# A change to a kernel

A Trainium2 kernel in Tile. Each change is traced through the code before it is run; then its result is given, and at the end why.

## The inputs

From the reference program:

~~~python
D_MODEL = 2048
BATCH = 1
SEQ = 128
DEPTH = 4
DEC_BATCH = 1
DEC_SEQ = 256
PAST_LEN = 128
GRID_W = 64
N_MIXERS = 3
HEAD_DIM = 128
EPS = 1e-6
NEG_INF = -1e30
ROPE_THETA = 10000.0
WIN_HEADS = D_MODEL // HEAD_DIM
WIN_KV_HEADS = WIN_HEADS // 4
WIN_WIDTH = WIN_HEADS * HEAD_DIM
WIN_KV_WIDTH = WIN_KV_HEADS * HEAD_DIM
WINDOW = 128
BLOCK = 128
NAT_HEADS = D_MODEL // HEAD_DIM
NAT_WIDTH = NAT_HEADS * HEAD_DIM
NAT_ROWS = 8
NAT_COLS = 16
NAT_QCOLS = 16
NAT_KCOLS = NAT_QCOLS + NAT_COLS
GMLP_WIDTH = 2 * D_MODEL
GMLP_GROUPS = 16
CHUNK = 128
kernel_name = 'hybrid_diffusion_prefix_step'
_drawn_inputs = setup_inputs
def setup_inputs(seed: int = 0) -> dict:
    key = jax.random.key(seed)
    ks = iter(jax.random.split(key, 32))
    nrm = lambda shape: jax.random.normal(next(ks), shape, jnp.float32)
    n_win, n_nat, n_gm = _n_of_kind(0), _n_of_kind(1), _n_of_kind(2)
    d = D_MODEL
    return {
        'x_prompt': nrm((BATCH, SEQ, d)),
        'x_sample': nrm((DEC_BATCH, DEC_SEQ, d)),
        'cache_win_k': nrm((DEC_BATCH, n_win, PAST_LEN, WIN_KV_HEADS, HEAD_DIM)),
        'cache_win_v': nrm((DEC_BATCH, n_win, PAST_LEN, WIN_KV_HEADS, HEAD_DIM)),
        'cache_nat_k': nrm((DEC_BATCH, n_nat, PAST_LEN, NAT_HEADS, HEAD_DIM)),
        'cache_nat_v': nrm((DEC_BATCH, n_nat, PAST_LEN, NAT_HEADS, HEAD_DIM)),
        'c': nrm((DEC_BATCH, d)),
        'c_ctx': nrm((d,)),
        'norm_g': 1.0 + 0.02 * nrm((DEPTH, d)),
        'w_ada': nrm((DEPTH, d, 3 * d)) * (0.2 * d ** -0.5),
        'b_ada': 0.02 * nrm((DEPTH, 3 * d)),
        'win_w_in': nrm((n_win, d, 2 * WIN_WIDTH + 2 * WIN_KV_WIDTH)) * d ** -0.5,
        'win_q_norm': 1.0 + 0.02 * nrm((n_win, HEAD_DIM)),
        'win_k_norm': 1.0 + 0.02 * nrm((n_win, HEAD_DIM)),
        'win_sink': nrm((n_win, WIN_HEADS)),
        'win_w_out': nrm((n_win, WIN_WIDTH, d)) * WIN_WIDTH ** -0.5,
        'nat_w_in': nrm((n_nat, d, 4 * NAT_WIDTH)) * d ** -0.5,
        'nat_q_norm': 1.0 + 0.02 * nrm((n_nat, HEAD_DIM)),
        'nat_k_norm': 1.0 + 0.02 * nrm((n_nat, HEAD_DIM)),
        'nat_rel_bias': 0.5 * nrm((n_nat, NAT_HEADS, 2 * NAT_ROWS - 1, 2 * NAT_COLS - 1)),
        'nat_w_out': nrm((n_nat, NAT_WIDTH, d)) * NAT_WIDTH ** -0.5,
        'gmlp_w_in': nrm((n_gm, d, 3 * GMLP_WIDTH)) * d ** -0.5,
        'gmlp_ln_g': 1.0 + 0.02 * nrm((n_gm, GMLP_WIDTH)),
        'gmlp_ln_b': 0.02 * nrm((n_gm, GMLP_WIDTH)),
        'gmlp_w_s': nrm((n_gm, GMLP_GROUPS, CHUNK, CHUNK)) * CHUNK ** -0.5,
        'gmlp_b_s': 1.0 + 0.02 * nrm((n_gm, GMLP_GROUPS, CHUNK)),
        'gmlp_w_out': nrm((n_gm, GMLP_WIDTH, d)) * GMLP_WIDTH ** -0.5,
    }
def setup_inputs(seed=0):
    import zlib
    import numpy as np
    out = dict(_drawn_inputs(seed))
    spreads = {}
    factors = {'cache_win_k': 8.0,
     'cache_win_v': 8.0,
     'cache_nat_k': 8.0,
     'cache_nat_v': 8.0,
     'norm_g': 2.816,
     'win_q_norm': 8.0,
     'win_k_norm': 2.699,
     'win_sink': 64.0,
     'win_w_out': 3.019,
     'nat_q_norm': 8.0,
     'nat_k_norm': 2.992,
     'nat_rel_bias': 8.0,
     'nat_w_out': 4.09,
     'gmlp_ln_g': 8.0,
     'gmlp_ln_b': 8.0,
     'gmlp_b_s': 8.0}
    for name, (base, spread) in spreads.items():
        noise = np.random.default_rng([zlib.crc32(name.encode()), seed]).standard_normal(out[name].shape)
        drawn = base * np.exp(spread * noise) if base else spread * noise
        out[name] = __import__('jax').numpy.asarray(drawn.astype(out[name].dtype))
    for name, factor in factors.items():
        out[name] = (out[name] * factor).astype(out[name].dtype)
    return out
~~~

## The kernel

This version passes the check below. Parts that the changes do not touch are left out, as marked.

~~~python
import heapq
import re
from itertools import chain
import concourse.bass as bass
import concourse.tile as tile
from concourse import mybir
from concourse.masks import make_identity
F32 = mybir.dt.float32
F32R = mybir.dt.float32r
BF16 = mybir.dt.bfloat16
AF = mybir.ActivationFunctionType
ALU = mybir.AluOpType
AX = mybir.AxisListType
P = 128
T = 384
D = 2048
EPS = 1e-6
NEG = -1e30
NR, NH, NL = 4, 3, 3
# ... lines 20 to 32 stand in the diff
    return bass.AP(ap.tensor, ap.offset, a)
class _Eng:
    def __init__(self, rec, name):
        self._r, self._n = rec, name
    def __getattr__(self, op):
        return lambda *a, **k: self._r.add(self._n, op, a, k)
class Rec:
    GRAIN = 8
    OUTS = ("out", "accum_out")
    def __init__(self, nc):
# ... lines 43 to 45 left out
        self.wr, self.rd, self.bank, self.tiles, self.main = {}, {}, {}, {}, None
        self.side, self.chunk = None, []
    @staticmethod
    def span(ap):
        if not hasattr(ap, "tensor"):
            ap = ap[:, :]
        name = re.match(r"[A-Za-z]+\d*", ap.tensor.name).group()
# ... lines 53 to 65 stand in the diff
        for s in ap.shape[1:]:
            n *= s
        return n
    def cost(self, e, op, a, k):
        n = self.cols(a[0] if a else k["out"])
        if e == "tensor":
            if op == "transpose":
                d = 84 if a[0].dtype == F32R else 109
            elif "tile_position" in k:
                d = 135
            elif a[2].dtype == F32R:
# ... lines 77 to 80 left out
        if e == "vector":
# ... lines 82 to 86 left out
            elif op == "scalar_tensor_tensor":
                d = n / 0.96 + (129 if hasattr(k["scalar"], "ap") else 70)
            elif op == "tensor_scalar":
# ... lines 90 to 93 left out
        if e == "scalar":
# ... lines 95 to 97 left out
            d += 95 if "accum_out" in k else 0
# ... lines 99 to 107 left out
    def add(self, e, op, a, k):
        i = len(self.ops)
        w = [k[x] for x in self.OUTS if x in k] + ([a[0]] if a else [])
        r = [v for x, v in k.items() if x not in self.OUTS] + list(a[1:])
# ... lines 112 to 137 stand in the diff
                    for x in self.rd.get((s[0], g), ()):
                        (order if self.ops[x][0] == e else data).add(x)
                if s[0][:2] == "bk" and e == "tensor":
                    x = self.bank.get(s[0])
                    if x is not None:
                        order.add(x)
                    self.bank[s[0]] = i
        if e == "tensor" and any(s and s[0] in ("hH", "hL") for s in r):
            if self.main is not None:
                order.add(self.main)
            self.main = i
            self.side = None
        elif e == "tensor" and (op == "transpose" or a[2].dtype == F32R):
            if self.side is None:
                self.side = i
            elif self.side != i:
                order.add(i - 1)
        else:
            self.side = None
        self.ops.append((e, op, a, k))
# ... lines 158 to 168 stand in the diff
            self.dep, self.dur, self.lat, self.eng, self.load = [], [], [], [], []
        order -= data
        self.dep.append([(x, True) for x in data] + [(x, False) for x in order])
        d, l = self.cost(e, op, a, k)
        self.dur.append(d)
        self.lat.append(l)
        self.eng.append("tensor vector scalar gpsimd sync".split().index(e))
        self.load.append(self.dma_bytes(a) / 395.0 if op == "dma_start" else 0)
    SEM = 45
    def join(self):
        for i, c in enumerate(self.chunk):
            if c != i:
                have = set(x for x, _ in self.dep[c])
# ... lines 182 to 191 left out
    def in_order(self, land=1500):
        n = len(self.ops)
        free, dma = [0.0] * 5, 0.0
        start, done = [0.0] * n, [0.0] * n
        for i in range(n):
# ... lines 197 to 200 left out
            if self.load[i]:
                dma = max(dma, t + 700) + self.load[i]
                done[i] = max(dma + land, t + self.lat[i])
# ... lines 204 to 206 left out
    def due(self, start):
        n = len(self.ops)
        late = [1e12] * n
        for i in range(n - 1, -1, -1):
            if self.eng[i] == 0:
                late[i] = start[i]
            for x, data in self.dep[i]:
                v = late[i] - (self.lat[x] + self.load[x] + self.SEM if data else 0)
                if v < late[x]:
                    late[x] = v
        return late
    MARGIN = 250
    def schedule(self, late, land=4000):
        n = len(self.ops)
        succ, left = [[] for _ in range(n)], [0] * n
        for i in range(n):
            left[i] = len(self.dep[i])
            for x, _ in self.dep[i]:
                succ[x].append(i)
        start, done = [0.0] * n, [0.0] * n
        free, dma = [0.0] * 5, 0.0
        wait, ready = [[] for _ in range(5)], [[] for _ in range(5)]
        key = [(float(i) if self.chunk[i] == i else -1.0) if self.eng[i] == 0 else late[i] for i in range(n)]
# ... lines 230 to 233 left out
        while count < n:
            best, be = None, None
            for e in range(5):
                if ready[e]:
                    t = free[e]
                elif wait[e]:
# ... lines 240 to 242 left out
                if best is None or t < best:
                    best, be = t, e
            e, t = be, best
            while wait[e] and wait[e][0][0] <= t:
# ... lines 247 to 249 left out
            if e in (1, 2) and wait[e]:
                end, hold = t + self.dur[i], None
                for est, j in wait[e]:
                    if est < end and late[j] < end and late[j] < late[i] and (hold is None or est < hold):
                        hold = est
                if hold is not None:
# ... lines 256 to 260 left out
            if self.load[i]:
                dma = max(dma, t + 700) + self.load[i]
                done[i] = max(dma + land, t + self.lat[i])
# ... lines 264 to 281 left out
class Net:
    def __init__(self, tc, pool, psum, dram, a):
        self.tc, self.nc, self.a = tc, Rec(tc.nc), a
        self.pe_t = self.dve_t = self.act_t = self.slot_t = 0.0
        self.lr = {}
        def t(name, cols, dt=F32):
            return pool.tile([P, cols], dt, name=name, tag=name)
        self.pool, self.seq = pool, 0
        self.hH, self.hL = t("hH", 16 * T, F32R), t("hL", 16 * T, F32R)
        self.pm, self.px = list(range(NPAIR)), []
        self.xt = [None] * NXP
# ... lines 293 to 303 stand in the diff
        self.mask = t("mask", 256, F32R)
        self.sel = t("sel", 4)
        self.spad = t("spad", 64)
        self.sT = t("sT", 32)
        self.normg = t("normg", 64)
        self.bada = t("bada", 192)
# ... lines 310 to 323 stand in the diff
        self.xs = dram.tile([P, 16 * T], F32, name="xs", tag="xs")
        self.misc = []
        self.headq, self.heads, self.head_gap = [], [], 99
        self.heads_done = 0
        self.convq, self.conv_limit, self.conv_done, self.burst = [], 0, 0, 1
        self.ada_half, self.ada_wait, self.ada_hold = -1, 0, False
# ... lines 330 to 337 left out
    def dma(self, out, in_):
        self.nc.sync.dma_start(out, in_)
    def _v(self, cost):
        self.dve_t = max(self.dve_t, self.slot_t) + cost
    def mm(self, out, lhsT, rhs, start, stop, **kw):
        self.pe_t += max(self._n(rhs) * (4 if rhs.dtype == F32 else 1), 128) / 2400 + 0.003
# ... lines 344 to 348 left out
    def tr(self, out, in_):
        self.pe_t += 0.084
        self.nc.tensor.transpose(out, in_, self.ident)
    def vtt(self, out, in0, in1, op):
        self._v(self._n(out) / 960 + 0.07)
        self.nc.vector.tensor_tensor(out=out, in0=in0, in1=in1, op=op)
    def vts(self, out, in0, s1, s2, op0, op1=None):
        self._v(self._n(out) / 1920 + 0.13)
        if op1 is None:
# ... lines 358 to 363 left out
    def vttr(self, out, in0, in1, op0, op1, scalar, acc):
        self._v(self._n(out) / 960 + 0.13)
        self.nc.vector.tensor_tensor_reduce(out=out, in0=in0, in1=in1, op0=op0, op1=op1, scale=1.0,
                                            scalar=scalar, accum_out=acc)
# ... lines 368 to 373 left out
    def act(self, out, in_, f=AF.Copy, **kw):
        self.act_t = max(self.act_t, self.slot_t) + self._n(in_) / 1190 + (0.25 if kw else 0.1)
        self.nc.scalar.activation(out, in_, f, **kw)
    def ev(self, out, in_):
        if self.act_t <= self.dve_t:
# ... lines 379 to 381 left out
    def split(self, h, l, src):
        self.act(h, src)
        self.vtt(l, src, h.bitcast(F32), ALU.subtract)
# ... lines 385 to 387 left out
    def new(self, tag, cols, dt=F32):
        self.seq += 1
        return self.pool.tile([P, cols], dt, name=f"{tag}_{self.seq}", tag=tag)
    def palloc(self, pref="m", dt=F32):
        for p in ((self.px, self.pm) if pref == "x" else (self.pm, self.px)):
            if p:
                i = p.pop(0)
                return i, self.new(f"pair{i}", 1536, dt)
        raise RuntimeError("no pair free")
    def prel(self, pr):
        i = pr[0]
        (self.pm if i < NPAIR else self.px).append(i)
    def scratch(self):
        a, b, c, d = (self.new(n, 896) for n in ("Pt", "PH", "PTH", "PLT"))
# ... lines 402 to 407 left out
    def stat(self):
        self.st_i = (self.st_i + 1) % len(self.st)
        return self.st[self.st_i]
    def gbank(self):
# ... lines 412 to 414 left out
        return self.bk[self.gl[self.g_i]]
    def abank(self):
        self.a_i = (self.a_i + 1) % len(self.al)
        return self.bk[self.al[self.a_i]]
    def banks(self, g, a):
        self.gl, self.al, self.g_i, self.a_i = g, a, -1, -1
    def start_stream(self, units):
        self.units = units
        self.idx, cnt = [], {"w": 0, "a": 0}
        for k, _ in units:
            k = "a" if k == "a" else "w"
            self.idx.append(cnt[k])
            cnt[k] += 1
        self.at = {q: [i for i, (k, _) in enumerate(units) if k == q] for q in "war"}
        self.freed, self.a_used = [False] * cnt["w"], 0
        self.at_a, self.a_last = {}, {}
        self.prepped = 0
# ... lines 432 to 440 stand in the diff
        while self.nd <= n and self.nd < len(self.units):
            k, m = self.units[self.nd][0], self.idx[self.nd]
            if k != "a" and m >= NR and not self.freed[m - NR]:
                break
            if k == "a":
# ... lines 446 to 449 left out
                self.at_a[self.nd] = self.new(tag, cols)
            self.dma(self.slot(self.nd), self.units[self.nd][1])
            self.nd += 1
    def prep(self, upto):
        while self.prepped <= upto and self.prepped < len(self.at["w"]):
# ... lines 455 to 461 left out
            self.lr[w] = self.dve_t
# ... lines 463 to 467 left out
    def take(self, pd=PD):
# ... lines 469 to 471 left out
        self.slot_t = self.pe_t
# ... lines 473 to 476 left out
        self.pe_t = max(self.pe_t, self.lr[w])
# ... lines 478 to 494 left out
    def bg(self):
        self.step_r()
        self.step_heads()
# ... lines 498 to 504 stand in the diff
                next(g)
            except StopIteration:
                self.misc.remove(g)
    def spawn(self, g):
# ... lines 509 to 512 left out
        self.misc.append(g)
    def step_heads(self):
# ... lines 515 to 521 left out
        if self.headq and self.head_gap >= HEAD_GAP[self.ada_layer] and self.headq[0][0]():
            g = self.headq.pop(0)[1]()
            next(g)
            self.heads.append(g)
            self.head_gap = 0
    def step_conv(self, burst=0):
        n, burst = 0, burst or self.burst
        while self.convq and n < burst and self.conv_done < self.conv_limit:
# ... lines 530 to 537 left out
    def force(self, what, cond):
        n = 0
        while not cond():
# ... lines 541 to 547 left out
    def dve_chunks(l):
        return 16 - 2 * len(PE_ADA[l]) - (2 * len(MAIN_CP) if l == 1 else 0)
    def ada_plan(self):
        self.aseq = []
        segs = [(0, 2)] + [(l, p) for l in (1, 2, 3) for p in range(3)]
        for s, (l, p) in enumerate(segs):
# ... lines 554 to 568 stand in the diff
        if half != self.ada_half:
            self.ada_half = half
# ... lines 571 to 599 stand in the diff
            self.ada_one()
    def mod(self, l, p, cond, c):
        col = cond * 48 + p * 16 + c
        return self.ada[l % 2][:, col:col + 1]
    def make_A(self, l, c0=0, n=16):
        ada = self.ada[l % 2].rearrange("p (c m) -> p c m", c=2)
        av = self.Av[l % 2].rearrange("p (c m) -> p c m", c=2)
        g = _bcast(self.normg[:, l * 16 + c0:l * 16 + c0 + n], 1, 2)
        self.vstt(av[:, :, c0:c0 + n], ada[:, :, 16 + c0:16 + c0 + n], 1.0, g, ALU.add, ALU.mult)
    def setup(self):
# ... lines 610 to 612 left out
        self.dma(craw, a["cT"])
        for i in range(NXP):
            self.xt[i] = self.new(f"pair{NPAIR + i}", 1536)
            self.dma(self.xt[i], a["xT"][:, i * 1536:(i + 1) * 1536])
# ... lines 617 to 622 left out
        self.vstt(th, th, 1.0, craw, ALU.add, ALU.mult)
        self.vts(self.sT, th, 0.5, None, ALU.mult)
        self.pad_s()
        nc.scalar.dma_start(self.normg, a["normg"])
        nc.scalar.dma_start(self.bada, a["bada"])
# ... lines 628 to 631 left out
    def setup2(self, step):
        crow, rtmp = self.cbc, self.aux
        if step == 0:
            self.dma(crow[0:2, :], self.a["crow"])
            self.dma(self.sink, bass.AP(self.a["sink"].tensor, 0, [[0, P], [1, 32]]))
            self.act(self.identR, self.ident)
        elif step < 3:
            r = crow[0:2, (step - 1) * 1024:step * 1024]
            self.act(rtmp[0:2, :1024], r, AF.Tanh, scale=0.5)
            self.vstt(rtmp[0:2, :1024], rtmp[0:2, :1024], 1.0, r, ALU.add, ALU.mult)
            self.vts(r, rtmp[0:2, :1024], 0.5, None, ALU.mult)
        elif step == 3:
            self.dma(self.srow, crow[0:2, :])
    def ssq(self, b, last):
        if b == 0:
            self.act(self.S, self.xc(b), AF.Square)
        else:
            self.sq = self.sqs[b % 2]
            self.act(self.sq, self.xc(b), AF.Square)
            if not last:
                self.vtt(self.S, self.S, self.sq, ALU.add)
    def rstd1(self, bank):
        st, st2 = self.stat(), self.stat()
        for n, src in enumerate((self.S, self.sq)):
# ... lines 656 to 658 left out
        self.vts(st[:, :3], bank[:, :3], 1.0 / D, EPS, ALU.mult, ALU.add)
        self.pow(st2[:, :3], st[:, :3])
        self.rst = st2
    def rstd2(self, bank):
        for t in range(3):
            d = self.diag[:, t * P:(t + 1) * P]
            self.vts(d, self.ident, self.rst[:, t:t + 1], None, ALU.mult)
# ... lines 666 to 686 left out
        self.ada_hold = True
# ... lines 688 to 744 left out
    def x_load(self, l, b):
        i = NPAIR + b // 4
        if b % 4 == 0:
            self.force("xpair", lambda: i in self.px)
            self.px.remove(i)
            self.xt[b // 4] = self.new(f"pair{i}", 1536)
        src = self.a["xT"] if l == 0 else self.xs
        self.dma(self.xc(b), src[:, b * T:(b + 1) * T])
    def w_out(self, l, parts, pairs):
        last = l == 3
        lag = []
        def store(b):
            self.dma((self.a["y"] if last else self.xs)[:, b * T:(b + 1) * T], self.xc(b))
# ... lines 758 to 764 left out
        banks = self.bk[4:6]
# ... lines 766 to 773 left out
        for p in range(parts):
            self.force("conv", lambda: self.conv_done >= 8 * p + 8)
            self.burst = 1
            if p == parts - 1:
                for i in pairs:
                    self.prel(i)
                assert len(self.pm) == NPAIR, self.pm
                self.scratch()
            for b in range(16):
# ... lines 783 to 788 left out
                for cond, lo, hi in ((0, 0, P), (1, P, T)):
                    xs = self.xc(b)[:, lo:hi]
                    self.vstt(xs, bank[:, lo:hi], self.mod(l, 2, cond, b), xs, ALU.mult, ALU.add)
                if p == parts - 1:
                    lag.append(b)
                if p == parts - 1 and b >= 12:
                    self.ada_hold = True
                if b < 15 or p < parts - 1:
                    self.bg()
                if p == parts - 1 and not last:
                    if b == 14:
                        units(0, CUT[0])
                    for n, cp in enumerate(PE_ADA[l + 1][:-2]):
                        if b == WO_AT[n]:
                            self.pe_ada_mm(self.bk[5])
                        elif b == WO_AT[n] + 1:
                            self.pe_ada_out(l + 1, cp, self.bk[5])
            self.conv_limit = max(self.conv_limit, 8 * p + 24)
        flush()
        if not last:
            units(CUT[0], CUT[1])
            self.rstd1(self.bk[7])
            units(CUT[1], CUT[2])
            self.rstd2(self.bk[6])
            units(CUT[2], 16)
            store(15)
            def outs(c):
                self.pe_ada_out(l + 1, PE_ADA[l + 1][c - 2], banks[c])
                if c == 0:
                    self.act(self.arow, banks[1][:, :256])
# ... lines 819 to 825 stand in the diff
        xv = X.rearrange("p (h a b f) -> p h a b f", h=4, a=2, b=2)
        tv = tmp.rearrange("p (h a b f) -> p h a b f", h=4, a=2, b=2)
        sv = S.rearrange("p (a b f) -> p a b f", a=2, b=2)
        for b in range(2):
            self.vtt(tv[:, :, :, b, :], xv[:, :, :, 1 - b, :], _bcast(sv[:, :, b, :], 1, 4), ALU.mult)
        x3 = X.rearrange("p (h d) -> p h d", h=4)
        self.vtt(x3, x3, _bcast(C, 1, 4), ALU.mult)
        self.vtt(X, X, tmp, ALU.add)
        self.prel(ti)
    def evac3(self, bk3, pr):
        for t in range(3):
            self.act(pr[:, t * 512:(t + 1) * 512], bk3[t])
    def k_gen(self, kind, li, grp, pi):
        pr = pi[1]
        st, st2, st3 = self.stat(), self.stat(), self.stat()
        yield
        self.squares(pr, st, 0, 6)
        yield
        self.squares(pr, st, 6, 12)
        yield
        self.vts(st2, st, 1.0 / P, EPS, ALU.mult, ALU.add)
        self.pow(st3, st2)
        yield
        for t in range(3):
            if t == 0 or kind == "nat":
                for h in range(4):
                    o = slice(t * 512 + h * P, t * 512 + h * P + P)
                    self.vstt(pr[:, o], pr[:, o], st3[:, t * 4 + h:t * 4 + h + 1], self.gk, ALU.mult, ALU.mult)
            else:
                X = pr[:, t * 512:(t + 1) * 512]
                self.rope(X, self.aux[:, 512 + (t - 1) * P:512 + t * P], self.aux[:, 768 + (t - 1) * P:768 + t * P])
                for h in range(4):
                    o = slice(t * 512 + h * P, t * 512 + h * P + P)
                    self.vts(pr[:, o], pr[:, o], st3[:, t * 4 + h:t * 4 + h + 1], None, ALU.mult)
            if t == 0:
# ... lines 861 to 863 left out
                self.dma(dst[:, n:n + 512], pr[:, :512])
            else:
                yield
        if kind == "win":
            c3 = pr[:, :512].rearrange("p (h d) -> p h d", h=4)
            self.vtt(c3, c3, _bcast(self.gq, 1, 4), ALU.mult)
            self.ck = self.new("ck", 1024, F32R)
# ... lines 871 to 873 left out
        for m in range(3):
            bank = self.abank()
            for i in range(4):
# ... lines 877 to 881 left out
                self.tr(bank[:, i * P:(i + 1) * P], pr[:, t * 512 + h * P:t * 512 + h * P + P])
# ... lines 883 to 885 left out
            elif m < 2:
                part = [d.rearrange("p (h x) -> p h x", h=4)[:, 2 * m:2 * m + 2, :256] for d in (dH, dL)]
                self.split(*part, bank.rearrange("p (h x) -> p h x", h=2))
            else:
                self.split(self.ck[:, :512], self.ck[:, 512:], bank)
# ... lines 891 to 893 left out
    def v_block(self, bk3, kind, li, grp):
        lo, hi, ri = self.palloc("m", F32R), self.palloc("m", F32R), self.palloc("x")
# ... lines 896 to 909 left out
    def q_gen(self, kind, li, grp, pi):
        pr = pi[1]
        st, st2, st3 = self.stat(), self.stat(), grp["cq"]
# ... lines 913 to 929 left out
    def head(self, kind, li, h, grp, kvg, zz):
# ... lines 931 to 935 left out
        bank, pr = self.abank(), grp["q"][1]
# ... lines 937 to 977 left out
        for t, lo, hi, src in seg:
# ... lines 979 to 990 left out
        for t, lo, hi, _ in seg:
# ... lines 992 to 1005 left out
        for lo, hi, b in ((0, 512, b0), (512, 896, b1[:, :T])):
# ... lines 1007 to 1042 left out
    def cache_gen(self, kind, n, grp):
        pi = self.palloc("x")
        pr = pi[1]
# ... lines 1046 to 1049 left out
        if kind == "win":
            kh, kl = (k[1].rearrange("p (h x) -> p h x", h=4)[:, :, 256:] for k in grp["k"])
            self.split(kh, kl, pr[:, :512].rearrange("p (h x) -> p h x", h=4))
        else:
            self.ck = self.new("ck", 1024, F32R)
            self.split(self.ck[:, :512], self.ck[:, 512:], pr[:, :512])
        self.cv = self.new("cv", 1024, F32R)
        self.split(self.cv[:, :512], self.cv[:, 512:], pr[:, 512:1024])
        self.prel(pi)
        grp["cache"] = True
    def tables_load(self, kind, li):
# ... lines 1061 to 1063 left out
        g = lambda t, o: self.dma(t, bass.AP(a["gvec"].tensor, o, [[0, P], [1, P]]))
        self.dma(t[:, 512:768], a["masks"][:, 0:256] if kind == "win" else a["masks"][:, 256:512])
        if kind == "win":
            g(self.gk, li * 512 + 256)
            g(self.gq, li * 512)
            for i, (tab, off) in enumerate((("rcos", 0), ("rsin", 128), ("rcos", 256), ("rsin", 384))):
                self.dma(self.aux[:, i * 256:(i + 1) * 256], a[tab])
# ... lines 1071 to 1078 left out
    def tables(self, kind):
        t = self.tb[1]
        self.act(self.mask, t[:, 512:768])
        if kind == "win":
            for i in range(4):
                v = self.aux[:, i * 256:(i + 1) * 256].rearrange("p (t d) -> p t d", t=2)
                self.vtt(v, v, _bcast(t[:, i * P:(i + 1) * P], 1, 2), ALU.mult)
        self.prel(self.tb)
    def attn_layer(self, l, kind, li):
# ... lines 1088 to 1099 left out
        def queue(grp, kvg):
            for i in range(4):
# ... lines 1102 to 1110 left out
                self.headq.append((ready, lambda h=h: self.head(kind, li, h, grp, kvg, self.zz)))
        def load():
            self.tables_load(kind, li)
        grps = [{"n": g, "cq": self.cqs[g]} for g in range(4)]
        if kind == "win":
# ... lines 1116 to 1121 stand in the diff
                self.v_block(bks[1], kind, li, kvg)
                self.spawn(self.gate_gen())
                z0 = 4
# ... lines 1125 to 1158 left out
        self.ada_need(l, 2)
        self.w_out(l, 2, self.zp)
        assert not self.heads and not self.headq and len(self.pm) == NPAIR, (self.heads, self.pm)
# ... lines 1162 to 1173 stand in the diff
            self.dma(lnb, bass.AP(a["lnb"].tensor, nb * 512, [[0, P], [1, 512]]))
        def loads2(nb):
            self.dma(wsb, a["wsT"][:, nb * 256:(nb + 1) * 256])
            self.dma(bsb, bass.AP(a["bs"].tensor, nb * 256, [[0, P], [1, 256]]))
        for nb in range(8):
# ... lines 1179 to 1184 stand in the diff
                nc.vector.bn_stats(bnv[:, t, nb, :], pr[:, t * 512:(t + 1) * 512])
            if nb == 0:
                loads(0)
                loads2(0)
            self.bg()
        st, st2 = self.stat(), self.stat()
        for t in range(3):
            nc.vector.bn_aggr(self.mv[:, 2 * t:2 * t + 2], bnv[:, t])
        self.vts(st[:, :3], self.mv.rearrange("p (t s) -> p s t", s=2)[:, 1, :], EPS, None, ALU.add)
        self.pow(st2[:, :3], st[:, :3])
        def norm_gen(nb):
            pr = vp[nb][1]
            for t in range(3):
                v = pr[:, t * 512:(t + 1) * 512]
                self.vts(v, v, self.mv[:, 2 * t:2 * t + 1], st2[:, t:t + 1], ALU.subtract, ALU.mult)
                self.vtt(v, v, lng, ALU.mult)
                self.vtt(v, v, lnb, ALU.add)
                yield
            if nb < 7:
                loads(nb + 1)
        def mix_gen(cb, ub, zb):
            nb, r = cb // 4, cb % 4
            pr = vp[nb][1]
            bank = self.abank()
            gi = r // 2
            for t in range(3):
                self.mm(bank[:, t * P:(t + 1) * P], pr[:, t * 512 + r * P:t * 512 + (r + 1) * P],
                        wsb[:, gi * P:(gi + 1) * P], True, True)
            t1 = t1t[:, (cb % 2) * T:(cb % 2 + 1) * T]
            tv = t1.rearrange("p (t i) -> p t i", t=3)
            self.vtt(tv, bank[:, :T].rearrange("p (t i) -> p t i", t=3), _bcast(bsb[:, gi * P:(gi + 1) * P], 1, 3), ALU.add)
            if r == 3:
# ... lines 1217 to 1225 stand in the diff
                loads2(nb + 1)
        ut, zt, t1t = self.new("Pt", 896), self.new("PH", 896), self.new("PLT", 896)
        ubs = [ut[:, :T], ut[:, T:2 * T]]
        zbs = [zt[:, :T], zt[:, T:2 * T]]
        for cb in range(32):
            ub, zb = ubs[cb % 2], zbs[cb % 2]
            if cb == 0:
                self.spawn(norm_gen(0))
            blocks = iter(self.a_blocks(2, True) if cb == 31 else chain(self.a_blocks(1), self.a_blocks(1)))
# ... lines 1235 to 1239 left out
            self.vstt(zb, zb, 1.0, bank[:, :T], ALU.add, ALU.mult)
            self.spawn(mix_gen(cb, ub, zb))
            if cb % 4 == 1 and cb < 28:
                self.spawn(norm_gen(cb // 4 + 1))
# ... lines 1244 to 1246 left out
        self.ada_need(l, 2)
        self.w_out(l, 4, gp)
        assert len(self.pm) == NPAIR, self.pm
    def pe_ada_unit(self, bank, u, i, r):
        pad = self.spad.rearrange("p (k m) -> p k m", k=2)
        for j in range(2):
            kc = 2 * u + j
            w = self.sT[:, 2 * kc:2 * kc + 2] if u else pad[:, j, :]
            for part in range(2):
                g = 2 * j + part
                self.pe_t -= 0.32
                self.mm(bank[32 * g:32 * g + (2 if u else 32), :256], w, r[:, j * 512 + part * 256:j * 512 + part * 256 + 256],
# ... lines 1259 to 1266 left out
    def pe_ada_out(self, l, cp, small):
        for k in range(2):
            self.mm(small[:, 256 + k * 4:260 + k * 4], self.arow[:, k * P:(k + 1) * P], self.sel, True, True)
        out = self.ada[l % 2].rearrange("p (c a k) -> p c a k", c=2, a=3)[:, :, 0:2, 2 * cp:2 * cp + 2]
        bb = self.bada[:, l * 48:l * 48 + 48].rearrange("p (a k) -> p a k", a=3)[:, 0:2, 2 * cp:2 * cp + 2]
        for cond in range(2):
            self.vtt(out[:, cond], small[:, 256:264].rearrange("p (k a c) -> p c a k", c=2, a=2)[:, cond], bb, ALU.add)
        self.make_A(l, 2 * cp, 2)
    def step_r(self):
        if self.r_done:
            cp, pi = self.r_done
            self.pe_ada_out(self.ada_layer + 1, cp, self.bk[self.r_bank])
            self.prel(pi)
            self.r_done = self.r_bank = None
        while self.pos < len(self.units) and self.units[self.pos][0] == "r":
# ... lines 1282 to 1286 left out
            bank = self.bk[self.r_bank]
# ... lines 1288 to 1293 left out
    def startup(self):
        kb, vb, sb = self.bk[0:3], self.bk[3:6], self.bk[6:8]
# ... lines 1296 to 1328 left out
        for cp in range(9):
# ... lines 1330 to 1332 left out
            def between(u):
                if cp == 0 and u == 3:
                    self.rstd1(sb[1])
                elif cp == 0 and u == 5:
# ... lines 1337 to 1340 left out
                elif u == 5:
# ... lines 1342 to 1344 left out
                elif u == 7:
# ... lines 1346 to 1371 left out
        self.px = list(range(NPAIR, NPAIR + NXP))
        return kb, vb
    def gate_gen(self):
        for h in range(4):
# ... lines 1376 to 1378 left out
            self.vstt(z, th, 1.0, z, ALU.add, ALU.mult)
# ... lines 1380 to 1382 left out
    def plan(self):
        a, u = self.a, []
        self.r_cps, late, ends = list(MAIN_CP), [], []
        def out(l, o):
            r = []
            for b in range(16):
                r.append(("w", o[b]))
                if l < 3:
                    for n, cp in enumerate(PE_ADA[l + 1]):
                        if cp < 6 and b == WO_AT[n]:
                            r += [("a", a["w_ada0"][l + 1, cp, j]) for j in range(8)]
                    if b == 14:
                        t = [("a", a["w_ada0"][l + 1, cp, j]) for cp in (6, 7) for j in range(8)]
# ... lines 1396 to 1403 stand in the diff
                li = l // 3
                B = lambda nb: [a["win_B"][li, nb, k] for k in range(8)]
                k, v, q = B(4), B(5), [B(i) for i in range(4)]
                z = [[a["win_Z%d" % li][p, b] for p in range(2)] for b in range(16 if li else 12)]
                if l == 0:
# ... lines 1409 to 1412 left out
                    u.append(("w", a["win_G"][7]))
# ... lines 1414 to 1416 left out
                for g in range(4):
# ... lines 1418 to 1421 left out
                    at.append(len(u))
                    u += [("w", s) for s in zs]
                for g in reversed(range(len(MAIN_CP) if l == 0 else 0)):
                    for j in reversed(range(8)):
                        u.insert(at[g] + R_AT[j], ("r", a["w_ada0"][1, MAIN_CP[g], j]))
                u += [("w", a["win_O"][li, 0, b]) for b in range(16)] + out(l, a["win_O"][li, 1])
            elif l == 1:
                B = lambda nb: [a["nat_B"][nb, k] for k in range(8)]
# ... lines 1430 to 1434 left out
            else:
                u += [("w", a["gm_V"][nb, k]) for nb in range(8) for k in range(8)]
                for cb in range(31):
                    u += [("w", a["gm_U"][p, cb]) for p in range(2)]
                    u += [("w", a["gm_Z"][p, cb]) for p in range(2)]
                u += [("w", a[n][p, 31]) for p in range(2) for n in ("gm_U", "gm_Z")]
                u += [("w", a["gm_O"][p, b]) for p in range(3) for b in range(16)] + out(l, a["gm_O"][3])
            ends.append(len(u))
        for end, t in reversed(list(zip(ends, late))):
# ... lines 1444 to 1446 left out
    def run(self):
        self.ada_layer = 0
        self.plan()
        self.setup()
# ... lines 1451 to 1457 stand in the diff
            elif l == 1:
                self.attn_layer(l, "nat", 0)
            else:
# ... lines 1461 to 1468 left out
def _arrays(inp):
# ... lines 1470 to 1478 left out
    o["bada"] = f["b_ada"].reshape(4, 48, P).transpose(2, 0, 1).reshape(P, 192)
# ... lines 1480 to 1482 left out
    o["w_adaT"] = wa.reshape(4, 2, 1024, 48, P).transpose(0, 3, 1, 4, 2)
# ... lines 1484 to 1536 left out
def build(shapes):
# ... lines 1538 to 1544 left out
    with tile.TileContext(nc) as tc:
        with tc.tile_pool(name="sb", bufs=1) as pool, \
                tc.tile_pool(name="ps", bufs=1, space=bass.MemoryType.PSUM) as psum, \
                tc.tile_pool(name="dr", bufs=1, space=bass.MemoryType.DRAM) as dram, \
# ... lines 1549 to 1563 left out
~~~

## The check

Each version is built for the chip and then run in the instruction-level simulator with its race detector on. The run must end, and the outputs must be finite and agree with the reference within bounds. A version can fail by a data race, a semaphore race, a deadlock, NaN or inf, wrong values, a read of memory that it has not written, or a refusal by the build. The simulator fills memory that was never written with NaN and refuses most reads of bytes that still belong to an earlier tile. Tile gives a tile its slot at its first write; tiles of one tag take their slots in the order in which the code first writes them, while other ready work may be reordered; a deadlock over slots is found when the kernel is built. The race detector takes semaphore waits and drains, with what follows from them, as order. Queue order serves between TensorE's matmuls and transposes, except in the row-tile case below; on another engine it does not order a compute instruction's write after an earlier compute instruction's read, whatever the distance. It also counts as data races, when nothing orders them, two engines on one PSUM bank and 32-partition quadrant, reads included; two matmuls from different row tiles of one tiling mode into one bank and quadrant; and two Pool instructions in which different Q7 cores both read or both write the same 16 partitions, the cores being counted from each operand's start partition. A wait on an engine's compute instruction covers its earlier compute instructions. Most reads of SBUF or PSUM bytes last written under another tensor's name are refused, padding included.

## Change 1, to the kernel above

~~~diff
--- before.py
+++ after.py
@@ -20,13 +20,13 @@
 ADA_SLACK = 1.2
 HEAD_GAP = (3, 4, 4, 3)
 WO_AT = (5, 10)
-MAIN_CP = (2, 3)
+MAIN_CP = ()
 R_AT = (1, 3, 5, 6, 8, 9, 11, 12)
 TAIL = 2
-PE_ADA = {1: (4, 5, 6, 7), 2: (6, 7), 3: (6, 7)}
+PE_ADA = {1: (6, 7), 2: (6, 7), 3: (6, 7)}
 CUT = (4, 7, 10)
 RD, PD = 5, 2
-NPAIR, NXP = 9, 4
+NPAIR, NXP, NAR = 8, 4, 3
 def _bcast(ap, axis, n):
     a = [list(x) for x in ap.ap]
     a.insert(axis, [0, n])
@@ -53,13 +53,17 @@
         p = [[int(v) for v in x] for x in ap.ap]
         if name in ("i", "o"):
             return None
-        if name in ("xs", "srow"):
-            return name, 0, 8, name
-        if name[:2] == "bk":
-            return name, 0, 8, name
-        lo = int(ap.offset) % max(p[0][0], 1)
-        hi = lo + sum(s * (n - 1) for s, n in p[1:] if s > 0) + 1
-        return name, lo, hi, ap.tensor.name
+        if name in ("xs", "srow") or name[:2] == "bk":
+            return name, (0,), ap.tensor.name
+        lo = [int(ap.offset) % max(p[0][0], 1)]
+        for st, n in p[1:-1]:
+            lo = [x + st * j for x in lo for j in range(n if st else 1)]
+        st, n = p[-1]
+        G = Rec.GRAIN
+        g = set()
+        for x in lo:
+            g.update(range(x // G, (x + st * (n - 1)) // G + 1))
+        return name, g, ap.tensor.name
     @staticmethod
     def cols(ap):
         n = 1
@@ -112,26 +116,25 @@
         w = [self.span(x) for x in w]
         r = [self.span(x) for x in r if hasattr(x, "ap") or hasattr(x, "tensor")]
         data, order = set(), set()
-        G = self.GRAIN
         for s in r + w:
             if s:
                 t = self.tiles.get(s[0])
-                if t is None or t[0] != s[3]:
+                if t is None or t[0] != s[2]:
                     for x in t[1] if t else ():
                         (order if self.ops[x][0] == e else data).add(x)
-                    self.tiles[s[0]] = s[3], [i]
+                    self.tiles[s[0]] = s[2], [i]
                 elif t[1][-1] != i:
                     order.add(t[1][0])
                     t[1].append(i)
         for s in r:
             if s:
-                for g in range(s[1] // G, (s[2] - 1) // G + 1):
+                for g in s[1]:
                     x = self.wr.get((s[0], g))
                     if x is not None:
                         data.add(x)
         for s in w:
             if s:
-                for g in range(s[1] // G, (s[2] - 1) // G + 1):
+                for g in s[1]:
                     x = self.wr.get((s[0], g))
                     if x is not None:
                         (order if self.ops[x][0] == e == "tensor" else data).add(x)
@@ -158,11 +161,11 @@
         self.chunk.append(i if self.side is None else self.side)
         for s in r:
             if s:
-                for g in range(s[1] // G, (s[2] - 1) // G + 1):
+                for g in s[1]:
                     self.rd.setdefault((s[0], g), []).append(i)
         for s in w:
             if s:
-                for g in range(s[1] // G, (s[2] - 1) // G + 1):
+                for g in s[1]:
                     self.wr[s[0], g] = i
                     self.rd[s[0], g] = []
         if not hasattr(self, "dep"):
@@ -293,11 +296,12 @@
         self.raw = [t(f"raw{i}", 1024) for i in range(NR)]
         self.H = [t(f"H{i}", 1024, F32R) for i in range(NH)]
         self.L = [t(f"L{i}", 1024, F32R) for i in range(NL)]
-        self.araw = [None, None]
+        self.araw = [None] * NAR
+        self.prod = t("prod", 1024)
         self.cbc = t("cbc", 2048)
         self.qT = t("qT", 2 * T, F32R)
         self.aux = t("aux", 1536)
-        self.junk = t("junk", 1024, BF16)
+        self.junk = t("junk", P, BF16)
         self.ident = t("ident", P)
         self.identR = t("identR", P, F32R)
         self.ones = t("ones", P)
@@ -310,14 +314,13 @@
         self.sink = t("sink", 32)
         self.gk, self.gq = t("gk", P), t("gq", P)
         self.ada = [t(f"ada{i}", 96) for i in range(2)]
-        self.accA = t("accA", 32)
+        self.accA = t("accA", 64)
         self.Av = [t(f"Av{i}", 32) for i in range(2)]
         self.st = [t(f"st{i}", 12) for i in range(6)]
         self.st_i = 0
         self.sm = [t(f"sm{i}", 24) for i in range(2)]
         self.cqs = [t(f"cq{i}", 12) for i in range(4)]
         self.c12 = t("c12", 12)
-        self.bn = t("bn", 3 * 8 * 6)
         self.mv = t("mv", 6)
         self.bk = [psum.tile([P, 512], F32, name=f"bk{i}", tag=f"bk{i}") for i in range(8)]
         self.srow = dram.tile([2, D], F32, name="srow", tag="srow")
@@ -432,9 +435,9 @@
     def a_place(self, n):
         if n < 64:
             n = n % 12
-            return (f"pair{n}", 1536) if n < 8 else (("araw0", "araw1", "ck", "cv")[n - 8], 1024)
-        n %= 11
-        return (f"pair{n}", 1536) if n < 9 else (("ck", "cv")[n - 9], 1024)
+            return (f"pair{n}", 1536) if n < 7 else (("araw0", "araw1", "araw2", "ck", "cv")[n - 7], 1024)
+        n %= 10
+        return (f"pair{n}", 1536) if n < 8 else (("ck", "cv")[n - 8], 1024)
     def slot(self, i):
         return self.at_a[i][:, :1024] if self.units[i][0] == "a" else self.raw[self.idx[i] % NR]
     def dma_upto(self, n):
@@ -498,7 +501,6 @@
         if max(self.dve_t, self.act_t) < self.pe_t + 2:
             self.step_misc()
         self.step_conv()
-        self.step_ada()
     def step_misc(self):
         for g in list(self.misc):
             try:
@@ -554,15 +556,16 @@
             if p == 2:
                 nbs = [32 + c for c in range(16)]
             else:
-                nbs = [part * 16 + c for c in range(8 * p, 8 * p + 8) for part in range(2) if c < self.dve_chunks(l)]
+                nbs = [part * 16 + c for part in range(2) for c in range(8 * p, 8 * p + 8) if c < self.dve_chunks(l)]
             for n, half in enumerate((0, 1) if s % 2 == 0 else (1, 0)):
                 self.aseq += [(l, p, nb, i, half, n) for i, nb in enumerate(nbs)]
         self.ada_at = self.ada_dma = 0
     def ada_fetch(self):
-        while self.ada_dma < min(self.ada_at + 2, len(self.aseq)):
+        while self.ada_dma < min(self.ada_at + NAR, len(self.aseq)):
             l, _, nb, _, half, _ = self.aseq[self.ada_dma]
-            self.araw[self.ada_dma % 2] = self.new(f"araw{self.ada_dma % 2}", 1024)
-            self.dma(self.araw[self.ada_dma % 2], self.a["w_adaT"][l, nb, half])
+            i = self.ada_dma % NAR
+            self.araw[i] = self.new(f"araw{i}", 1024)
+            self.dma(self.araw[i], self.a["w_adaT"][l, nb, half])
             self.ada_dma += 1
     def ada_one(self):
         l, p, nb, i, half, second = self.aseq[self.ada_at]
@@ -571,29 +574,20 @@
             for cond in range(2):
                 self.dma(self.cbc[:, cond * 1024:(cond + 1) * 1024],
                          self.srow[cond:cond + 1, half * 1024:(half + 1) * 1024].to_broadcast([P, 1024]))
-            self.ada_wait = 1
-            return
-        r = self.araw[self.ada_at % 2]
-        for cond in range(2):
-            acc = self.accA[:, cond * 16 + i:cond * 16 + i + 1]
-            if second:
-                init, out = acc, self.ada[l % 2][:, cond * 48 + nb:cond * 48 + nb + 1]
-            else:
-                init, out = self.bada[:, l * 48 + nb:l * 48 + nb + 1], acc
-            self.vttr(self.junk, r, self.cbc[:, cond * 1024:(cond + 1) * 1024], ALU.mult, ALU.add, init, out)
+        r = self.araw[self.ada_at % NAR]
+        for cond, o in enumerate((self.prod, r)):
+            self.vtt(o, r, self.cbc[:, cond * 1024:(cond + 1) * 1024], ALU.mult)
+            k = second * 32 + cond * 16 + i
+            self.act(o, o, accum_out=self.accA[:, k:k + 1])
         self.ada_at += 1
-    def step_ada(self):
-        if self.ada_at >= len(self.aseq) or self.ada_hold:
-            return
-        self.ada_fetch()
-        if self.ada_wait > 0:
-            self.ada_wait -= 1
-            return
-        l, p = self.aseq[self.ada_at][:2]
-        if l > self.ada_layer + 1 or (self.ada_layer == 0 and (l, p) == (1, 2)):
-            return
-        if self.dve_t + 2.4 <= self.pe_t + ADA_SLACK:
-            self.ada_one()
+        if second and (self.ada_at == len(self.aseq) or self.aseq[self.ada_at][:2] != (l, p)):
+            n = (i + 1) // (1 if p == 2 else 2)
+            self.vtt(self.accA[:, :32], self.accA[:, :32], self.accA[:, 32:], ALU.add)
+            acc = self.accA[:, :32].rearrange("p (c m) -> p c m", c=2)
+            out = self.ada[l % 2].rearrange("p (c m) -> p c m", c=2)
+            for j, o in enumerate((32,) if p == 2 else (8 * p, 16 + 8 * p)):
+                b = _bcast(self.bada[:, l * 48 + o:l * 48 + o + n], 1, 2)
+                self.vtt(out[:, :, o:o + n], acc[:, :, j * n:j * n + n], b, ALU.add)
     def ada_need(self, l, p):
         while self.ada_at < len(self.aseq) and self.aseq[self.ada_at][:2] <= (l, p):
             self.ada_fetch()
@@ -819,7 +813,7 @@
             self.outs = outs
     def squares(self, pr, st, lo, hi):
         for i in range(lo, hi):
-            self.act(self.junk[:, :P], pr[:, i * P:(i + 1) * P], AF.Square, accum_out=st[:, i:i + 1])
+            self.act(self.junk, pr[:, i * P:(i + 1) * P], AF.Square, accum_out=st[:, i:i + 1])
     def rope(self, X, C, S):
         ti = self.palloc("x")
         tmp = ti[1][:, :512]
@@ -1116,6 +1110,7 @@
             kvg, z0 = {"n": 0}, 0
             if l == 0:
                 bks = self.startup()
+                self.ada_need(1, 1)
                 self.banks([6, 7, 0, 1], [2, 3, 4, 5])
                 self.tables(kind)
                 kb(bks[0], kvg)
@@ -1162,12 +1157,11 @@
     def gmlp_layer(self, l):
         a, nc = self.a, self.nc
         self.banks([0, 1, 2, 3, 4, 5], [6, 7])
-        vp, gp = [], []
+        vp, gp, gch = [], [], []
         self.gdone = 0
         self.convq = [((lambda c=c: self.gdone > c),
-                       (lambda c=c: gp[c // 4][1][:, (c % 4) * T:(c % 4 + 1) * T])) for c in range(32)]
+                       (lambda c=c: gch[c])) for c in range(32)]
         self.conv_limit = self.conv_done = 0
-        bnv = self.bn.rearrange("p (t n s) -> p t n s", t=3, n=8)
         lng, lnb, wsb, bsb = self.aux[:, :512], self.aux[:, 512:1024], self.aux[:, 1024:1280], self.aux[:, 1280:1536]
         def loads(nb):
             self.dma(lng, bass.AP(a["lng"].tensor, nb * 512, [[0, P], [1, 512]]))
@@ -1179,6 +1173,8 @@
             bk3 = self.b_block(self.h_ahead(l) if nb == 0 else None)
             vp.append(self.palloc())
             pr = vp[nb][1]
+            if nb == 0:
+                bnv = self.new("PTH", 896)[:, :144].rearrange("p (t n s) -> p t n s", t=3, n=8)
             for t in range(3):
                 self.act(pr[:, t * 512:(t + 1) * 512], bk3[t], AF.Gelu_apprx_tanh)
                 self._v(0.6)
@@ -1217,9 +1213,15 @@
                 self.prel(vp[nb])
             yield
             self.vtt(t1, t1, ub, ALU.mult)
-            if r == 0:
+            if cb == 0:
+                gch.extend(self.new(tag, 1024)[:, i * T:(i + 1) * T] for tag in ("ck", "cv") for i in range(2))
+            elif cb < 4:
+                pass
+            elif r == 0:
                 gp.append(self.palloc())
-            g = gp[nb][1][:, r * T:(r + 1) * T]
+            if cb > 3:
+                gch.append(gp[-1][1][:, r * T:(r + 1) * T])
+            g = gch[cb]
             self.vstt(g, t1, 0.5, zb, ALU.mult, ALU.mult)
             self.gdone = cb + 1
             if r == 3 and nb < 7:
@@ -1396,8 +1398,8 @@
                         r += t[:CUT[0]]
                         t = t[CUT[0]:]
                     elif b == 15:
-                        r += t[:11 - CUT[0]]
-                        late.append(t[11 - CUT[0]:])
+                        r += t[:10 - CUT[0]]
+                        late.append(t[10 - CUT[0]:])
             return r
         for l in range(4):
             if l in (0, 3):
@@ -1451,7 +1453,7 @@
         for l in range(4):
             self.ada_layer = l
             if l:
-                self.ada_need(l, 0)
+                self.ada_need(min(l + 1, 3), 1 if l < 3 else 2)
                 self.make_A(l, 0, min(8, self.dve_chunks(l)))
             if l in (0, 3):
                 self.attn_layer(l, "win", l // 3)
~~~

### Trace

1. The hunks in order.
 - Constants: `MAIN_CP` empty, `PE_ADA[1]` is (6, 7), `NPAIR` 9 to 8, new `NAR` = 3.
 - `Rec.span` returns a set of 8-element grains and the name at index 2; the users of `s[1]`, `s[2]`, `s[3]` follow.
 - Buffers: third `araw` tag, new `prod` (1024 F32), `junk` cut to 128 BF16, `accA` 64 columns, `bn` removed.
 - `a_place`: 12 places for n < 64 (pair0-6, araw0-2, ck, cv), then 10 (pair0-7, ck, cv).
 - `step_ada` is removed; `ada_one` uses a product, an `accum_out` sum and a final add; `ada_need` is called after startup and at each layer's top.
 - `squares` uses the whole of `junk`.
 - `gmlp_layer`: `bnv` inside a PTH tile; a list `gch`, whose first four entries come from tags `ck` and `cv`.
 - `plan`: 11 becomes 10 in the tail of `w_out`.

2. Constants. `dve_chunks(1)` is 16 - 2*2 - 0 = 12, and PE covers cp 6 and 7, chunks 12 to 15, so all 16 are covered. `PE_ADA[l + 1][:-2]` is empty, so the mid-loop `pe_ada_mm` has no trip; `PE_ADA[l + 1][c - 2]` for c = 0, 1 gives 6, 7. With `MAIN_CP` empty no "r" unit is planned. This closes.

3. `span`. Do all users fit the three-tuple? `t[0] != s[2]` and `self.tiles[s[0]] = s[2], [i]` use the name; `for g in s[1]` runs over the set, and `(0,)` serves the banks and DRAM. For a 3-D pattern the middle dimensions are expanded (`range(n if st else 1)`) and the last dimension gives a range. An innermost step of 0 gives one grain, which is right. For a 2-D pattern `p[1:-1]` is empty. These dependencies decide recorded order, while Tile still makes the semaphores from real accesses. This closes.

4. Space per partition. Removed: one pair 6144, `bn` 576, `junk` 2048 - 256 = 1792, together 8512 bytes. Added: `araw2` 4096, `prod` 4096, `accA` 128, together 8320. The total drops by 192 bytes, so no refusal for space.

5. `a_place`. n = 63 goes to pair3, n = 64 gives 4, pair4, whose previous user was n = 52. n = 67 takes pair7, 68 ck (previous n = 58), 69 cv (59), 70 pair0 (60), 71 pair1 (61). x pairs are pair8 to pair11, so none collide. The tail takes 4 at b = 14, 6 at b = 15, ten places in all, and the remaining six are late. The wait logic on `a_last` is left out, but the sizes agree with ten places.

6. The ada sum. Segment (0, 2) has 16 entries, k = second*32 + cond*16 + i covers 0 to 63, so all of `accA` is written before the first 64-column add. For (1, 0), i ends at 15 and n = 8: outputs at 0 and 16. For (1, 1), c is 8 to 11 in two parts, i ends at 7, n = 4: outputs at 8 and 24, reading j*4. Unused columns hold earlier finite sums. Operands are SBUF F32; an in-place ACTIVATE with an accumulator output is a plain form. `araw` index `ada_at % NAR` matches the fetch `ada_dma % NAR` with at most three ahead. The last three trips fetch fewer, by `min`. This closes.

7. Timing of ada. `ada_need(1, 1)` after startup does (0, 2), (1, 0), (1, 1) before layer 0's `w_out`. At l = 1 `ada_need(2, 1)` does (1, 2) too, since (1, 2) < (2, 1), and writes `ada[0]`, which layer 0 has finished with. At l = 3 it is (3, 2). `srow` is written in `setup2` step 3; the call sites are left out.

8. `bnv` in a PTH tile: `bn_stats` writes all 3*8*6 = 144 columns, which fit 896, and `bn_aggr` reads the same tile. The later `new` calls in `gmlp_layer` use other tags, Pt, PH and PLT among them, so PTH keeps its tile until `w_out`'s `scratch`. This closes.

9. `gch`. The line is `gch.extend(self.new(tag, 1024)[:, i * T:(i + 1) * T] for tag in ("ck", "cv") for i in range(2))`. How many tiles does it make? The element expression holds the call, so it runs once for each (tag, i): four calls, four tiles.
 - gch[0]: first `ck` tile, columns 0-383.
 - gch[1]: a second `ck` tile, columns 384-767.
 - gch[2], gch[3]: likewise two `cv` tiles.
 The pool has `bufs=1`, so the two `ck` tiles share one slot. Disjoint columns do not help, since the slot belongs to a whole tile.

10. Who reads gch[0], and when? `convq` entry c = 0 returns `gch[0]`, and conversion needs `conv_done < conv_limit`; `conv_limit` is set to 0 at the layer's start. `w_out` forces it at the latest, with `self.force("conv", lambda: self.conv_done >= 8 * p + 8)`. Conversion refills the hidden blocks that the gm_O matmuls read; its body is left out. Until cb = 31 those blocks `hH`, `hL` are the input of the U and Z matmuls. So gch[0] must live until cb = 31.

11. Meanwhile mix_gen(1) executes `g = gch[cb]` and `self.vstt(g, t1, 0.5, zb, ...)`, the first write of the second `ck` tile. Tile lets it have the slot only after the first `ck` tile is released, which needs every access of that tile, including the conversion's read. Could that read be moved ahead? It writes blocks still read by U/Z matmuls up to cb = 31. Those depend on the evacuations into `zbs[cb % 2]`: the cb = 3 Z result goes to zbs[1], which must wait for mix_gen(1)'s `vstt` to read `zb`. So write of gch[1] waits for the read of gch[0], which waits for cb = 3 and later, which waits for the write of gch[1]. The cycle has no slack.

12. Could `Rec` break it? In `add`, a new name on tag `ck` makes the new access depend on the old tile's accesses recorded so far: only the write of gch[0]. The later read of the old name is recorded after the write of gch[1], so the recorded order keeps the interleaving. `cv` (gch[2], gch[3]) repeats the fault.

13. gch from cb = 4 on: `gp.append(self.palloc())` once per four, index `gp[-1]`. vp uses 8 pairs and mix_gen(3) releases vp[0] before cb = 4 allocates, so this part closes.

14. Weighing. The slot cycle on `ck` is certain on every schedule and is found when the kernel is built, before any simulated read of stale bytes. A refused read of the older tile's bytes would be the alternative only if the slot were handed over early, which the release rule excludes. The forecast is a deadlock over the `ck` slot, met at build.

Verdict before the run: it deadlocks (chance of passing: 3 in 100).

### Result

The version deadlocked.

~~~text
DeadlockException: Deadlock detected!
Tile ck_549_675 (needed by I-14149, InstTensorScalarPtr from kernel.py::284) is waiting for a slot of tag 'ck' of pool 'sb' (bufs=1); all of that tag's slots are held by ck_548_674.
If the tiles on a line above must be live at the same time, raise bufs= for their tag or give some of them another tag.
  line 1558, in kernel: nc, _ = build({n: v.shape for n, v in arrays.items()})
  line 1547, in build: with tile.TileContext(nc) as tc:
~~~

## Trying a fix

Steps 9 to 11 found it: `ck_548_674` is the first `ck` tile, holding the slot (`bufs=1`); `ck_549_675` is the second, whose first write is I-14149, the `vstt` into `g`. A repair must make one tile per tag, covering `cv` too, and slice it twice.

~~~diff
--- before.py
+++ after.py
@@ -1215,5 +1215,6 @@
             self.vtt(t1, t1, ub, ALU.mult)
             if cb == 0:
-                gch.extend(self.new(tag, 1024)[:, i * T:(i + 1) * T] for tag in ("ck", "cv") for i in range(2))
+                cks = [self.new(tag, 1024) for tag in ("ck", "cv")]
+                gch.extend(x[:, i * T:(i + 1) * T] for x in cks for i in range(2))
             elif cb < 4:
                 pass
~~~

Two tiles now serve four chunks, columns 0-383 and 384-767 of each, so no later chunk waits for a slot and space is unchanged. Both tiles stay live until their chunks are converted; `w_out`'s tail, where `a_place` reuses `ck` and `cv`, comes after all 32 are forced. The remaining risk is a fault in the new ada sum, the `bnv` tile or the eight pairs that the build's deadlock hid. Recording got through its asserts, which favours a pass. Chance of passing: 85 in 100.

The patched version passed the check.

The pass confirms that two sliced tiles remove the slot cycle. The patch cures the fault for the check, gives up nothing of the change, and was not run on a chip. "must make one tile per tag" is too strong: separate tags would also serve, space allowing. "no later chunk waits for a slot" is false: from `cb` 4 on, `palloc` takes pairs that `vp` held. The claim on `w_out`'s tail rests partly on left-out lines.

## Why change 1 failed

The rule, from the message, is that tiles of one tag share its `bufs` slots, and a slot belongs to a whole tile, whatever columns are used. Before the change these lines kept to it: `gp.append(self.palloc())` ran once per four blocks, and `gp[nb][1][:, r * T:(r + 1) * T]` only sliced the one tile.

On a chip. The build stops while the instructions are being ordered, so no program exists and nothing reaches a chip.

The trace in hindsight. The forecast was right. Step 9 decided it by counting four calls of `self.new`, and steps 11 and 12 gave the order behind the wait; the message confirms the wait itself for `ck`, not the path through the conversion. Step 6 is false in "The last three trips fetch fewer": the trip with three entries left still fetches one, as in the steady state, so only the last two fetch none. Its "has 16 entries" counts `nbs`; the segment puts 32 entries into `aseq`, 16 for each half, and the range of k stands. Step 1 is loose in "at each layer's top": that call stands under `if l:`, so layer 0 does not make it. Steps 10 and 11 rested on the left-out conversion body, step 5 on left-out wait logic and step 7 on left-out `setup2` calls. The `cv` repeat named in step 12 was not reached by the failing run; the patched version does not have it. The passing run settles, for the simulator, the doubts left open over `a_place` and `srow`.

To carry over. When a change hands out column slices of a pool tile inside a generator or loop, count how often the allocating call runs; with bufs=1, two tiles of one tag that must be live together cannot both hold the slot.
